# A change to a kernel

A Trainium2 kernel in raw Bass. Each change is traced through the code before it is run; then its result is given, and at the end why.

## The inputs

From the reference program:

~~~python
D_MODEL = 2048
BATCH = 1
SEQ = 256
DEPTH = 2
DEC_BATCH = 8
DEC_SEQ = 8
PAST_LEN = 256
PAGE_SIZE = 128
N_EVEN = (DEPTH + 1) // 2
N_ODD = DEPTH // 2
W_LRU = D_MODEL // 2
H_LRU = 16
BLK_LRU = W_LRU // H_LRU
CONV_LRU = 4
LRU_C = 8.0
H_ATT = 8
DV = (D_MODEL // 2) // H_ATT
DH = DV // 2
W_ATT = H_ATT * DV
W_IN_EVEN = 3 * W_ATT + 2 * W_LRU
W_OUT_EVEN = W_ATT + W_LRU
W_SC = D_MODEL
SC_CONV = 3
D_FF = 4 * D_MODEL
ROPE_THETA = 10000.0
RMS_EPS = 1e-6
Q_BLOCK = 128
NEG_INF = -1e30
kernel_name = "hybrid_rglru_diffattn_shortconv_decode_step"
~~~

The reference program's inputs, by name, type and shape:

~~~text
x_prompt: float32 [1, 256, 2048]
x_sample: float32 [8, 8, 2048]
cache_k: float32 [1, 20, 128, 8, 128]
cache_v: float32 [1, 20, 128, 8, 128]
state_lru_h: float32 [1, 8, 1024]
state_lru_conv: float32 [1, 8, 3, 1024]
state_sconv: float32 [1, 8, 2, 2048]
page_table: int32 [8, 2]
c_prompt: float32 [1, 2048]
c_sample: float32 [8, 2048]
norm_mix: float32 [2, 2048]
norm_mlp: float32 [2, 2048]
ada_mix_w: float32 [2, 2048, 6144]
ada_mix_b: float32 [2, 6144]
ada_mlp_w: float32 [2, 2048, 6144]
ada_mlp_b: float32 [2, 6144]
mlp_w1: float32 [2, 2048, 8192]
mlp_w2: float32 [2, 8192, 2048]
w_in_even: float32 [1, 2048, 5120]
w_out_even: float32 [1, 2048, 2048]
lru_conv_w: float32 [1, 4, 1024]
lru_conv_b: float32 [1, 1024]
lru_wa: float32 [1, 16, 64, 64]
lru_ba: float32 [1, 16, 64]
lru_wx: float32 [1, 16, 64, 64]
lru_bx: float32 [1, 16, 64]
lru_lam: float32 [1, 1024]
q_norm: float32 [1, 64]
k_norm: float32 [1, 64]
lambda_q1: float32 [1, 64]
lambda_k1: float32 [1, 64]
lambda_q2: float32 [1, 64]
lambda_k2: float32 [1, 64]
subln: float32 [1, 128]
w_in_odd: float32 [1, 2048, 6144]
sconv_w: float32 [1, 3, 2048]
w_out_odd: float32 [1, 2048, 2048]
~~~

## The kernel

This version passes the check below. Parts that the changes do not touch are left out, as marked.

~~~python
from contextlib import ExitStack, contextmanager
import numpy as np
import concourse.bass as bass
from concourse import mybir
F32 = mybir.dt.float32
F32R = mybir.dt.float32r
I32 = mybir.dt.int32
ALU = mybir.AluOpType
ACT = mybir.ActivationFunctionType
AX_X = mybir.AxisListType.X
P = 128
D = 2048
KT = D // P
SEQ, NB, DS = 256, 8, 8
TS = NB * DS
T = SEQ + TS
NC = 1 + NB
# ... lines 18 to 20 left out
FF = 8192
BLOCKS = FF // D
PAST, PAGE = 256, 128
PAGES = PAST // PAGE
SLOTS = 4
COLS = 256
GCOLS = 512
WIDE = 6
FIRST = 7
NARROW = 4
LATE = 7
# ... lines 32 to 44 left out
NVEC = _n
# ... lines 46 to 95 left out
        self.base, self.off = 0, 0
# ... lines 97 to 99 left out
    def up(self, n=1):
        self.off += n
        return self.now
@contextmanager
def looped(eng, lo, hi, per):
    if hi - lo == 1:
        yield lo
        return
    before = [(t, t.base, t.off) for t in per]
    with eng.Fori(lo, hi) as i:
        for t, base, off in before:
            t.base, t.off = base + i * per[t], off - lo * per[t]
        yield i
    for t, base, off in before:
        added = t.off - (off - lo * per[t])
        assert added == per[t], f"a turn adds {added}, not {per[t]}"
        t.base, t.off = base, off + (hi - lo) * per[t]
def trunk_kernel(nc, A, O):
    with ExitStack() as ctx:
# ... lines 119 to 125 left out
        def at(name, offset, shape, dt=F32):
            return nc.alloc_sbuf_tensor_at(name, shape, dt, offset=offset)
# ... lines 128 to 131 left out
        TILE = 4 * T
        xT = new("xT", [P, KT, T])
        RH = region(2 * KT * TILE)
        h_hi = at("h_hi", RH, [P, KT, T], F32R)
        h_lo = at("h_lo", RH + KT * TILE, [P, KT, T], F32R)
        RU = region(2 * KT * TILE)
        u_hi = at("u_hi", RU, [P, KT, T], F32R)
        u_lo = at("u_lo", RU + KT * TILE, [P, KT, T], F32R)
        raw = new("raw", [P, SLOTS, 4, COLS])
        RW = region(2 * 4 * SLOTS * 4 * COLS)
        w_hi = at("w_hi", RW, [P, SLOTS, 4, COLS], F32R)
        w_lo = at("w_lo", RW + 4 * SLOTS * 4 * COLS, [P, SLOTS, 4, COLS], F32R)
# ... lines 144 to 176 left out
        RM = region(14848)
        tmp4 = at("tmp4", RM + 4608, [P, 2, 4, T])
        mtmp = at("mtmp", RM + 4608, [P, 2, 2, T])
# ... lines 180 to 220 left out
        mm = ctx.enter_context(nc.psum_tensor("mm", [P, 3, 2, 512], F32))
        aux = ctx.enter_context(nc.psum_tensor("aux", [P, 2, 512], F32))
        acc = aux[:, 1, :]
        acc_gate = mm[:, 2, 1, :]
# ... lines 225 to 230 left out
        late_slot = [late_rows[:, n] for n in range(LATE - 2)] + [second_row, narrow_row]
        def C(name, rows=P):
# ... lines 233 to 250 left out
        hi_ready, lo_ready = sems("hi_ready lo_ready")
        chunk_used = sems("chunk_used")
        pair_free = sems("pair_free")
        relu_out = sems("relu_out")
# ... lines 255 to 257 left out
        late_in = [sem(f"late_in{s}") for s in range(LATE)]
        late_used = sem("late_used")
        narrow_in, second_in = sem("narrow_in"), sem("second_in")
# ... lines 261 to 275 left out
        u_val, u_hi_ready, u_ready = sems("u_val u_hi_ready u_ready")
# ... lines 277 to 292 left out
        st_rowT, st_row = sems("st_rowT st_row")
# ... lines 294 to 296 left out
        def slab(W, row, col):
            def at_chunk(s):
                return W[row + 512 * s:row + 512 * (s + 1), bass.ds(col, COLS)].rearrange("(k p) n -> p k n", p=P)
            return at_chunk
# ... lines 301 to 306 left out
        ADA = [A["ada_mix_w"][0], A["ada_mlp_w"][0], A["ada_mix_w"][1], A["ada_mlp_w"][1]]
        ADA_B = [ROW["ada_mix_b"], ROW["ada_mlp_b"], ROW["ada_mix_b"] + 48, ROW["ada_mlp_b"] + 48]
        GAIN = [ROW["norm_mix"], ROW["norm_mlp"], ROW["norm_mix"] + KT, ROW["norm_mlp"] + KT]
        MOD_READY = [8, 15, 21, 21]
        H_READY = [0, 10, 16, 22]
        UNITS = [(0, 1), (1, 1), (2, 2), (4, 4), (8, 4), (12, 4)]
        X_READY = [1, 9, 41, 49, 81]
# ... lines 314 to 319 stand in the diff
        @block.sync
        def _(sp):
            K, KW, KN = Tally(), Tally(), Tally()
            def load(src):
                slot = K.off % SLOTS
                if not (isinstance(K.now, int) and K.now < SLOTS):
                    sp.wait_ge(lo_ready, K.now - 3)
                sp.dma_start(raw[:, slot, :, :], src).then_inc(landed[slot], 16)
                K.up()
            def load_quad(src):
                for s in range(SLOTS):
                    load(src(s))
            def ada_first(n):
                slot = n % FIRST
                if n >= FIRST:
                    sp.wait_ge(first_used, n - (FIRST - 1))
                sp.dma_start(first_slot(n), ada_slab(ADA[0], n % 8, OPENING[n // 8] * GCOLS)
                             ).then_inc(first_in[slot], 16)
            def ada_wide(a, part, first=0, last=KT):
                for n in range(first, last):
                    slot = KW.now % WIDE
                    if KW.now >= WIDE:
                        sp.wait_ge(wide_used, KW.now - (WIDE - 1))
                    sp.dma_start(wide_slot[slot], ada_rows(ADA[a], P * n, part)).then_inc(wide_in[slot], 16)
                    KW.up()
            def part_rows(W1_sources, a, part, row):
                for n in range(4):
                    sp.wait_ge(narrow_used, KN.now - 1)
                    into, landed_in = ((narrow_row, narrow_in), (second_row, second_in))[n % 2]
                    sp.dma_start(into, ada_rows(ADA[a], row + P * n, part)).then_inc(landed_in, 16)
                    KN.up()
                    for src in W1_sources[2 * n - 2:2 * n + 2] if n % 2 else ():
                        load(src)
            def ada_narrow(a, g, tiles):
                if not (isinstance(KN.now, int) and KN.now == 0):
                    sp.wait_ge(narrow_used, KN.now)
                sp.dma_start(narrow[:, :, :], ada_burst(ADA[a], tiles[0], g * GCOLS)).then_inc(narrow_in, 16)
# ... lines 357 to 400 left out
            sp.wait_ge(first_used, 80 - 80 % FIRST)
# ... lines 402 to 409 left out
            sp.wait_ge(narrow_used, KN.now)
            ada_wide(1, 1, 1, 2)
            sp.wait_ge(chunk_used, 80)
# ... lines 413 to 417 left out
            def late_row(n):
                if n >= LATE:
                    sp.wait_ge(late_used, n - (LATE - 1))
                rows = ada_rows(ADA[2], P * n, 0) if n < KT else ada_rows(ADA[2], P * (n - KT + 2), 1)
                sp.dma_start(late_slot[n % LATE], rows).then_inc(late_in[n % LATE], 16)
            for c in range(8, 32):
                if c == 10:
                    sp.wait_ge(h_ready, 10)
                    sp.wait_ge(wide_used, KW.now)
                for n in LATE_ROWS.get(c, ()):
                    late_row(n)
                load(slab(A["w_out_even"][0], 0, c // 4 * COLS)(c % 4))
            def side_by_side(W, row, col, half, apart=COLS):
# ... lines 431 to 436 stand in the diff
                W1, W2 = mlp_weights(layer)
                with looped(sp, 0, KT // 4, {K: 8}) as j:
                    for half in range(2):
                        load_quad(side_by_side(W1, 0, b * D + j * (2 * COLS), half))
                with looped(sp, 0, KT // 2, {K: 4}) as j:
                    load_quad(inward(W2, b, j))
            def feed_with_ada(b, a, part, after, first=False):
                W1, W2 = mlp_weights(0)
                def turn(first, second, *where):
                    part_rows([f(s) for f in (first, second) for s in range(SLOTS)], *where)
                if first:
# ... lines 448 to 477 stand in the diff
            stores = [0]
            def store(dst, src):
                pool.dma_start(dst, src).then_inc(stored, 16)
                stores[0] += 1
            pool.dma_start(ptab[:, :], A["page_table"].rearrange("(o a) c -> o (a c)", o=1)).then_inc(tab_in, 16)
# ... lines 483 to 529 left out
            for k in range(4):
                cols = slice(512 * k, 512 * k + 512)
# ... lines 532 to 537 left out
        def _(act):
            K, G, U, AG, AF, AN = Tally(), Tally(), Tally(), Tally(), Tally(), Tally()
            N = [0]
            fn = nc.scalar.activation
            def split(n=4):
                for _ in range(n):
                    slot = K.off % SLOTS
                    act.wait_ge(landed[slot], (K.now - slot) * 4 + 16)
                    if not (isinstance(K.now, int) and K.now < SLOTS):
                        act.wait_ge(chunk_used, K.now - 3)
                    fn(w_hi[:, slot], raw[:, slot], ACT.Copy).then_inc(hi_ready, 1)
                    K.up()
            def multiplied(ahead=4):
                act.wait_ge(chunk_used, K.now - ahead)
# ... lines 552 to 630 left out
            def prompt(n, u):
                first, count = UNITS[u]
# ... lines 633 to 637 left out
            def high(n, u):
                first, count = UNITS[u]
# ... lines 640 to 654 left out
            def first_high(n):
                act.wait_ge(h_scaled, 6 * n + 1)
                fn(h_hi[:, 0, 0:SEQ], tmp4[:, 0, 0, 0:SEQ], ACT.Identity, bias=mod[:, n, 0, 0:1]).then_inc(h_prompt, 1)
                act.wait_ge(h_val, 6 * n + 1)
                fn(h_hi[:, 0, SEQ:T], tmp4[:, 0, 0, SEQ:T], ACT.Copy).then_inc(h_hi_ready, 1)
# ... lines 660 to 672 left out
                N[0] += 1
            def rounds(n):
                with looped(act, 0, n, {K: 4}):
                    split()
            def out_rows(k):
# ... lines 678 to 689 stand in the diff
                        hidden(0, i * 4, ahead=2)
                        split(3)
                        hidden(1, i * 4 + 2)
                    if ahead:
                        rounds(8)
# ... lines 695 to 701 stand in the diff
                else:
                    with looped(act, 0, 4, {K: 8, U: 2}) as i:
                        split(5)
                        hidden(0, i * 4, ahead=2)
                        split(3)
# ... lines 707 to 720 left out
            for p in range(4):
# ... lines 722 to 727 left out
                if p == 0:
                    logarithm()
                    act.dma_start(const[:, far], A["const"][:, far]).then_inc(in_far, 16)
# ... lines 731 to 762 left out
            for i in range(17):
# ... lines 764 to 775 left out
                if i != 8:
                    n = i if i < 8 else i - 1
                    tok, cols = (vtok, ktok)[n // 8], slice((n % 8) * P, (n % 8) * P + P)
# ... lines 779 to 875 left out
            fn(lrow[:, 0:512], mm[0:36, 2, 0, :], ACT.Copy)
            fn(lrow[:, 512:1024], aux[0:36, 0, :], ACT.Copy).then_inc(l_row, 1)
            rounds(5)
            split(2)
            norm()
# ... lines 881 to 894 stand in the diff
            for n in range(2):
                fn(srow_out[:, 512 * n:512 * n + 512], aux[0:18, n, :], ACT.Copy)
                last_copy = fn(srow_out[:, 1024 + 512 * n:1536 + 512 * n], mm[0:18, 2, n, :], ACT.Copy)
            last_copy.then_inc(st_row, 1)
            rounds(6)
# ... lines 900 to 904 left out
        def _(dve):
            K, G, U, steps = Tally(), Tally(), Tally(), Tally()
            G.off = 2
            N = [0]
# ... lines 909 to 912 left out
            def settle():
                dve.wait_ge(vec_steps, steps.now)
            def split(n=4):
                for _ in range(n):
                    slot = K.off % SLOTS
                    dve.wait_ge(hi_ready, K.now + 1)
                    v.tensor_tensor(w_lo[:, slot], raw[:, slot], w_hi[:, slot].bitcast(F32), ALU.subtract
                                    ).then_inc(lo_ready, 1)
                    K.up()
            def multiplied(ahead=4):
                dve.wait_ge(chunk_used, K.now - ahead)
# ... lines 924 to 957 left out
            AG, AT, X, R, SQ = Tally(), Tally(), Tally(), Tally(), Tally()
# ... lines 959 to 1215 left out
            def outward(n, squares=True, mid=None):
                per = {K: 8, G: 2, X: 2, steps: 2}
# ... lines 1218 to 1249 left out
            def out_rows(k):
                for tt, rows in ((0, P), (2, TS)):
                    dve.wait_ge(yt_t, 3 * k + tt + 1)
                    v.tensor_copy(ytok[0:rows, tt, 512 * k:512 * k + 512], out_bank(tt)[0:rows, :]).then_inc(y_rows, 1)
            def mlp(n, last, parts=False):
                def hidden(r, j):
                    R.up()
                    dve.wait_ge(relu_out, R.now)
                    v.tensor_tensor(mtmp[:, r], mtmp[:, r], mtmp[:, r], ALU.mult).then_inc(u_val, 1)
                    U.up()
# ... lines 1260 to 1271 stand in the diff
                        NU.up(4)
                    if ahead:
                        outward(n, squares, (lambda: ada_part(2, 2, acc_gate, narrow_used, NU.now)) if gate else None)
                    else:
                        for j in range(7):
                            if j in OUT_AFTER:
                                split(2)
                                out_rows(OUT_AFTER[j])
                                split(2)
                            else:
                                split()
                            residual(j % 2, 2 * j, n)
                        residual(1, 14, n, ahead=0)
# ... lines 1285 to 1296 stand in the diff
            NU = Tally()
            def project(r, j, ahead=4):
                multiplied(ahead)
                v.tensor_copy(pj[:, bass.ds(j, 2), :], mm[:, r, :, 0:T]).then_inc(pair_free, 1)
                G.up()
            def conv_and_gelu(i):
                gate = pj[:, bass.ds(i * 2 + 24, 2), :]
# ... lines 1304 to 1321 left out
                def gelu(n):
# ... lines 1323 to 1326 left out
                    elif n == 2:
                        v.tensor_tensor(g_tmp[:, :, :], g_tmp[:, :, :], gate, ALU.mult).then_inc(g_poly, 1)
# ... lines 1329 to 1452 left out
            def s_columns(b):
                now, before = 8 * (b % 4), 8 * ((b - 1) % 4)
# ... lines 1455 to 1481 left out
            def low(n, turn):
                first = 4 * n if n < 2 else 16 + 4 * n
                dve.wait_ge(y_hi, turn)
                v.tensor_tensor(h_lo[:, 4 * n:4 * n + 4, :], pj[:, first:first + 4, :],
                                h_hi[:, 4 * n:4 * n + 4, :].bitcast(F32), ALU.subtract).then_inc(h_ready, 1)
# ... lines 1487 to 1490 left out
            def samples_back():
                dve.wait_ge(s_back, 1)
                for n in range(4):
                    rows, cols = slice(4 * (n % 2), 4 * (n % 2) + 4), slice(SEQ + 32 * (n // 2), SEQ + 32 * (n // 2) + 32)
# ... lines 1495 to 1516 left out
            with looped(dve, 1, 3, {K: 8, G: 2, X: 2, SQ: 2, steps: 4}) as i:
# ... lines 1518 to 1520 left out
                residual(1, i * 4 + 2, 0, squares=True)
            ada_part(2, 0, acc, late_used, KT)
            last_pairs(0)
            norm()
            mlp(1, 0, True)
# ... lines 1526 to 1534 stand in the diff
                step(v.tensor_tensor(c_p[:, :, 2:2 + SEQ], mm[:, 1, :, 0:SEQ], mtmp[:, 0, :, 0:SEQ], ALU.mult))
                G.up(2)
                v.tensor_tensor(c_s[:, :, :, 2:2 + DS], mm[:, 1, :, SEQ:T].rearrange("p t (b q) -> p t b q", b=NB),
                                mtmp[:, 0, :, SEQ:T].rearrange("p t (b q) -> p t b q", b=NB), ALU.mult).then_inc(pair_free, 2)
                dve.wait_ge(pair_free, G.now)
# ... lines 1540 to 1542 left out
                dve.wait_ge(u_ready, U.now)
                for k in range(3):
                    if k:
                        settle()
                    for m in range(2):
# ... lines 1548 to 1550 left out
                        if k == 0:
                            v.tensor_scalar(out_p, c_p[:, m, 0:SEQ], w, None, ALU.mult)
                            ins = v.tensor_scalar(out_s, c_s[:, m, :, 0:DS], w, None, ALU.mult)
                        else:
                            v.scalar_tensor_tensor(out_p, c_p[:, m, k:k + SEQ], w, out_p, ALU.mult, ALU.add)
# ... lines 1556 to 1562 stand in the diff
                U.up()
# ... lines 1564 to 1569 stand in the diff
            out_rows(3)
        @block.tensor
        def _(pe):
            K, G, R, F, KF, KW, KN = Tally(), Tally(), Tally(), Tally(), Tally(), Tally(), Tally()
            N = [0]
            def mul(out, lhsT, rhs, first, last):
                return nc.tensor.matmul(out, lhsT, rhs, start=first, stop=last)
            def pair(r, hi, lo, inputs=None, free=None, count=G, before=None, between=None):
                pe.wait_ge(*(free or (pair_free, G.now + 1)))
                for s in range(SLOTS):
                    slot = K.off % SLOTS
                    if before is not None:
                        before(s)
                    pe.wait_ge(lo_ready, K.now + 1)
                    for kk in range(4):
                        k = 4 * s + kk
                        if inputs is not None:
                            inputs(s, kk)
                        for m in range(2):
                            out, cols = mm[:, r, m, 0:T], slice(P * m, P * m + P)
                            mul(out, w_hi[:, slot, kk, cols], hi[:, k, :], k == 0, False)
                            mul(out, w_hi[:, slot, kk, cols], lo[:, k, :], False, False)
                            ins = mul(out, w_lo[:, slot, kk, cols], hi[:, k, :], False, k == KT - 1)
                    ins.then_inc(chunk_used, 1)
                    K.up()
                    if between is not None:
                        between(s)
                count.up()
            def last_pair(r, hi, lo):
                pe.wait_ge(pair_free, G.now + 1)
                for s in range(SLOTS):
                    slot = K.off % SLOTS
                    pe.wait_ge(lo_ready, K.now + 1)
                    for m, kk in ((m, kk) for m in range(2) for kk in range(4)) if s == 3 else (
                            (m, kk) for kk in range(4) for m in range(2)):
                        k = 4 * s + kk
                        out, cols = mm[:, r, m, 0:T], slice(P * m, P * m + P)
# ... lines 1607 to 1614 left out
            def both_pairs(hi, lo, free, inputs=None, count=G, before=None):
                def product(r, k, w, last=False):
                    for m in range(2):
                        out, cols = mm[:, r, m, 0:T], slice(P * m, P * m + P)
                        mul(out, w_hi[:, w, k % 4, cols], hi[:, k, :], k == 0, False)
                        mul(out, w_hi[:, w, k % 4, cols], lo[:, k, :], False, False)
                        ins = mul(out, w_lo[:, w, k % 4, cols], hi[:, k, :], False, k == KT - 1)
                    if last:
                        ins.then_inc(chunk_used, 1)
                done = 0
                if inputs:
                    done = 2
                    for n in range(2):
                        pe.wait_ge(*free[n])
                    if before is not None:
                        before(0)
                    pe.wait_ge(lo_ready, K.now + 2)
                    inputs(0, 0, True)
                    for part in range(2):
                        if part:
                            inputs(0, 0)
                        for r in range(2):
                            w = (K.off + r) % SLOTS
                            for m in range(2):
                                out, cols = mm[:, r, m, 0:T], slice(P * m, P * m + P)
# ... lines 1640 to 1649 left out
                for n in range(done, 2 * SLOTS):
                    r, s, slot = n % 2, n // 2, K.off % SLOTS
                    if n < 2:
                        pe.wait_ge(*free[n])
                    if before is not None:
                        before(n)
                    pe.wait_ge(lo_ready, K.now + 1)
                    for kk in range(4):
                        if inputs and r == 0:
                            inputs(s, kk)
# ... lines 1660 to 1665 stand in the diff
                    pair(1, hi, lo)
                    n -= 2
                if n:
                    with looped(pe, 0, n // 2, {K: 8, G: 2}):
                        pair(0, hi, lo)
# ... lines 1671 to 1674 left out
            def ada_first(count):
                for n in range(KF.now, KF.now + count):
                    slot, c = n % FIRST, n % 8
                    if c == 0 and n:
                        pe.wait_ge(ada_copied, F.now)
                    pe.wait_ge(first_in[slot], 16 * (n // FIRST + 1))
# ... lines 1681 to 1683 left out
            def part_tile(bank, k, row):
                cols = row.rearrange("p (t s i) -> p s t i", s=4, i=32)
                for n in range(4):
                    strip = slice(32 * n, 32 * n + 32)
                    ins = mul(bank[strip, :].rearrange("p (t i) -> p t i", i=32), cs[:, k, :], cols[:, n], k == 0, k == KT - 1)
                return ins
            def ada_wide():
                slot, k = KW.now % WIDE, KW.now % KT
                if k == 0:
                    pe.wait_ge(ada_turned, KW.now // KT + 1)
                pe.wait_ge(wide_in[slot], 16 * (KW.now // WIDE + 1))
                part_tile(acc, k, wide_slot[slot]).then_inc(wide_used, 1)
                KW.up()
            def ada_two(bank, k):
                for n in range(2):
                    pe.wait_ge((narrow_in, second_in)[n], 16 * (IN[n] + 1))
                    part_tile(bank, k + n, (narrow_row, second_row)[n]).then_inc(narrow_used, 1)
                    IN[n] += 1
            def ada_part(bank, k):
                pe.wait_ge(narrow_in, KN.now * 16 + 16)
                part_tile(bank, k, narrow_row).then_inc(narrow_used, 1)
                KN.up()
            def ada_narrow(tiles):
                if tiles[0] == 0 and not (isinstance(F.now, int) and F.now == 0):
                    pe.wait_ge(ada_copied, F.now)
                pe.wait_ge(narrow_in, KN.now * 16 + 16)
# ... lines 1710 to 1719 left out
                    ins = mul(folded[:, NC * t:NC * t + NC], ares[:, P * t:P * t + P], C("fold"), True, True)
                ins.then_inc(fold_done, 1)
            def turn_with_part(hi, lo, bank, first, inputs=None, free=(None, None), count=G, after=None):
                def burst(first):
                    return lambda s: ada_part(bank, first + s // 2) if s % 2 == 0 else None
# ... lines 1725 to 1741 stand in the diff
                def burst(first):
                    return lambda s: ada_narrow(range(first + 2 * s, first + 2 * s + 4)) if s % 2 == 0 else None
                pair(0, hi, lo, inputs, free[0], count, before=burst(0))
                pair(1, hi, lo, None, free[1]() if free[1] else None, count, before=burst(8),
                     between=after or (lambda s: fold() if s == 2 else None))
            def h_inputs(count):
                def wait(s, kk, high=False):
                    if high:
                        pe.wait_ge(h_hi_ready, 6 * H_READY.index(count) + 1)
                    elif s == 0 and kk < 3:
                        pe.wait_ge(h_ready, count + kk + 1)
                    elif kk == 0:
                        pe.wait_ge(h_ready, count + s + 3)
                return wait
            def half_pair(r, s, inside=None):
                slot = K.off % SLOTS
                pe.wait_ge(lo_ready, K.now + 1)
                pe.wait_ge(h_ready, 6 + (s + 2) % 4 + 1)
                for kk in range(4):
                    for m in range(2):
                        out, cols = mm[:, r, m, 0:T], slice(P * m, P * m + P)
# ... lines 1763 to 1768 left out
                ins.then_inc(chunk_used, 1)
# ... lines 1770 to 1785 left out
            def turn(out, in_, rows=P):
                return nc.tensor.transpose(out, in_, const[0:rows, 0:rows])
# ... lines 1788 to 1792 left out
            def x_tiles(half):
                pe.wait_ge(in_x[half], 32)
                for j in range(8 * half, 8 * half + 8):
                    if j >= 4:
                        pe.wait_ge((x_even, x_odd)[j % 2], (j - 4) // 2 + 1)
                    for tt in range(3):
                        rows = P if tt < 2 else TS
# ... lines 1800 to 1814 left out
            for a in range(3):
                rows = min(P, NVEC - P * a)
# ... lines 1817 to 1962 left out
            def s_sums(b):
                pe.wait_ge(s_w, b + 1)
                for k in range(3):
                    rows, at_col = P if k < 2 else TS, 64 * k
                    ins = mul(mm[0:rows, 2, b % 2, at_col:at_col + 64], s_s[:, b % 2, P * k:P * k + rows], C("comb"), True, True)
                ins.then_inc(s_wT, 1)
            def s_values(b):
# ... lines 1970 to 1972 left out
                for half in range(2):
                    for k in range(3):
                        rows = P if k < 2 else TS
# ... lines 1976 to 2007 left out
            pe.wait_ge(pair_free, G.now + 2)
# ... lines 2009 to 2022 left out
            for j in range(LT):
                bank = (mm[0:36, 2, 0, :], aux[0:36, 0, :])[j // 4]
# ... lines 2025 to 2028 left out
            for j in range(1, 6):
                def burst(s):
                    for n in range(4 * j - 4, 4 * j) if s == 0 and j < 5 else ():
                        pe.wait_ge(late_in[n % LATE], 16 * (n // LATE + 1))
                        part_tile(acc, n, late_slot[n % LATE]).then_inc(late_used, 1)
                if j < 5:
                    pair(j % 2, h_hi, h_lo, before=burst)
            last_pair(1, h_hi, h_lo)
            def u_block():
# ... lines 2038 to 2051 stand in the diff
                            pair(r, u_hi, u_lo)
                    if b == BLOCKS - 1:
                        pair(0, u_hi, u_lo)
                        last_pair(1, u_hi, u_lo)
            def out_turns(k):
                pe.wait_ge(x_ready, X_READY[4] - (0, 2, 4, 6)[3 - k])
                if k:
                    pe.wait_ge(y_tok, k)
                    pe.wait_ge(y_rows, 2 * k)
                for tt in range(3):
                    rows = P if tt < 2 else TS
                    for m in range(4):
                        ins = turn(out_bank(tt)[0:rows, P * m:P * m + P], xT[:, 4 * k + m, P * tt:P * tt + rows])
# ... lines 2065 to 2073 stand in the diff
                    if b < BLOCKS - 1:
                        with looped(pe, 1, 4, {K: 8, G: 2}):
                            for r in range(2):
                                pair(r, u_hi, u_lo)
                    else:
                        for j in range(2, 8):
                            pair(j % 2, u_hi, u_lo)
                            if j in OUT_AFTER:
                                out_turns(OUT_AFTER[j])
            UB = Tally()
            IN = [KN.now, 0]
            pe.wait_ge(l_row, 1)
# ... lines 2086 to 2095 stand in the diff
            for j in range(KT):
                bank = aux[0:18, j // 4, :] if j < 8 else mm[0:18, 2, (j - 8) // 4, :]
                ins = turn(bank[:, P * (j % 4):P * (j % 4) + P], stage[:, j, :])
            ins.then_inc(st_rowT, 1)
            pair(1, u_hi, u_lo)
# ... lines 2101 to 2123 left out
def kernel(**inputs):
# ... lines 2125 to 2129 left out
    A = {name: nc.dram_tensor(f"in_{name}", a.shape, mybir.dt.from_np(a.dtype), kind="ExternalInput").ap()
# ... lines 2131 to 2135 left out
~~~

## The check

Each version is built for the chip and then run in the instruction-level simulator with its race detector on. The run must end, and the outputs must be finite and agree with the reference within bounds. A version can fail by a data race, a semaphore race, a deadlock, NaN or inf, wrong values, a read of memory that it has not written, or a refusal by the build. The simulator fills memory that was never written with NaN and refuses most reads of bytes that still belong to an earlier tile.

## Change 1, to the kernel above

~~~diff
--- before.py
+++ after.py
@@ -314,6 +314,7 @@
         OUT_AFTER = {3: 0, 5: 1, 6: 2}
         OPENING = [0, 4, 1, 5, 2, 6, 3, 7, 8, 9]
         BURSTS = [2, 2, 1, 1, 1, 1, 0, 0]
+        FIRST_BLOCK = [(8, 0, 2), (1, 1, 2), (1, 2, 2), (7, 0, 2), (1, 1, 2), (7, 0, 2), (1, 1, 2), (4, 2, 2)]
         LATE_ROWS = {10: [0], 11: [1], 12: [2], 13: [3], 14: [4], 15: [5], 16: [6], 20: [7], 21: [8], 22: [9], 23: [10],
                      24: [11], 25: [12], 26: [13], 27: [14], 28: [15],
                      30: [16], 31: [17]}
@@ -431,6 +432,13 @@
                 return lambda n: slab(W, row, col + n % 2 * apart)(2 * half + n // 2)
             def mlp_weights(layer):
                 return A["mlp_w1"][layer], A["mlp_w2"][layer].rearrange("(b s k p) n -> b s p k n", b=BLOCKS, s=SLOTS, p=P)
+            def three_abreast(W, cols):
+                return [slab(W, 0, c)(q) for q in range(SLOTS) for c in cols]
+            def first_block(W1):
+                out = three_abreast(W1, [n * COLS for n in range(3)])
+                for n in (3, 5):
+                    out += [slab(W1, 0, (n + m) * COLS)(q) for q in range(SLOTS) for m in range(2)]
+                return out + [slab(W1, 0, 7 * COLS)(q) for q in range(SLOTS)]
             def inward(W2, b, j):
                 return lambda s: W2[bass.ds(b, 1), s, :, :, bass.ds(j * COLS, COLS)].rearrange("o p k n -> p (o k) n")
             def feed_forward(layer, b):
@@ -448,30 +456,42 @@
                     for n, (into, landed_in) in enumerate(((narrow_row, narrow_in), (second_row, second_in))):
                         sp.dma_start(into, ada_rows(ADA[a], P * n, part)).then_inc(landed_in, 16)
                         KN.up()
-                    load_quad(side_by_side(W1, 0, 0, 1))
-                    load_quad(side_by_side(W1, 0, 2 * COLS, 0))
-                with looped(sp, 1 if first else 0, 3, {K: 8, KN: 4}) as j:
-                    turn(side_by_side(W1, 0, b * D + j * (2 * COLS), 1), side_by_side(W1, 0, b * D + (j + 1) * (2 * COLS), 0),
-                         a, part, j * (4 * P))
-                turn(side_by_side(W1, 0, b * D + 6 * COLS, 1), inward(W2, b, 0), a, part, 12 * P)
+                    chunks = first_block(W1)
+                    for src in chunks[4:12]:
+                        load(src)
+                    for j in range(1, 3):
+                        part_rows(chunks[4 + 8 * j:12 + 8 * j], a, part, j * (4 * P))
+                    part_rows(chunks[28:32] + [inward(W2, b, 0)(q) for q in range(SLOTS)], a, part, 12 * P)
+                else:
+                    with looped(sp, 0, 3, {K: 8, KN: 4}) as j:
+                        turn(side_by_side(W1, 0, b * D + j * (2 * COLS), 1),
+                             side_by_side(W1, 0, b * D + (j + 1) * (2 * COLS), 0), a, part, j * (4 * P))
+                    turn(side_by_side(W1, 0, b * D + 6 * COLS, 1), inward(W2, b, 0), a, part, 12 * P)
                 turn(inward(W2, b, 1), inward(W2, b, 2), 2, 2, b * (4 * P))
                 with looped(sp, 3, KT // 2, {K: 4}) as j:
                     load_quad(inward(W2, b, j))
                 if after is not None:
                     load_quad(side_by_side(W1, 0, after, 0))
-            load_quad(side_by_side(A["mlp_w1"][0], 0, 0, 0))
+            for src in first_block(A["mlp_w1"][0])[0:4]:
+                load(src)
             sp.wait_ge(late_used, KT)
             feed_with_ada(0, 2, 1, D, True)
             with looped(sp, 1, BLOCKS - 1, {K: 64, KN: 20}) as b:
                 feed_with_ada(b, 3, b - 1, (b + 1) * D)
             feed_with_ada(3, 3, 2, None)
-            with looped(sp, 1, KT // 2 + 1, {K: 12}) as j:
+            for src in three_abreast(A["w_in_odd"][0], (D, 2 * D, 0)):
+                load(src)
+            with looped(sp, 2, KT // 2 + 1, {K: 12}) as j:
                 end = sp.snap(j * COLS)
                 for half in range(2):
                     load_quad(side_by_side(A["w_in_odd"][0], 0, end + (D - COLS), half, D))
                 load_quad(slab(A["w_in_odd"][0], 0, end - COLS))
             matrix(A["w_out_odd"][0], 8)
-            with looped(sp, 0, BLOCKS, {K: 64}) as b:
+            for src in first_block(A["mlp_w1"][1]):
+                load(src)
+            with looped(sp, 0, KT // 2, {K: 4}) as j:
+                load_quad(inward(mlp_weights(1)[1], 0, j))
+            with looped(sp, 1, BLOCKS, {K: 64}) as b:
                 feed_forward(1, b)
         @block.gpsimd
         def _(pool):
@@ -678,12 +698,19 @@
                 act.wait_ge(yt_t, 3 * k + 2)
                 fn(ytok[:, 1, 512 * k:512 * k + 512], out_bank(1), ACT.Copy).then_inc(y_tok, 1)
             def mlp(last):
-                def hidden(r, j, ahead=4):
+                def hidden(r, j, ahead=4, buf=None):
                     multiplied(ahead)
-                    fn(mtmp[:, r], mm[:, r, :, 0:T], ACT.Relu).then_inc(relu_out, 1)
+                    kept = mtmp[:, r if buf is None else buf]
+                    fn(kept, mm[:, r, :, 0:T], ACT.Relu).then_inc(relu_out, 1)
                     act.wait_ge(u_val, U.now + 1)
-                    fn(u_hi[:, bass.ds(j, 2), :], mtmp[:, r], ACT.Copy).then_inc(u_hi_ready, 1)
+                    fn(u_hi[:, bass.ds(j, 2), :], kept, ACT.Copy).then_inc(u_hi_ready, 1)
                     U.up()
+                def first_block():
+                    for p, (n, r, ahead) in enumerate(FIRST_BLOCK):
+                        split(n)
+                        hidden(r, 2 * p, ahead, p % 2)
+                    split(2)
+                    rounds(8)
                 def block_(ahead):
                     with looped(act, 0, 4, {K: 8, U: 2}) as i:
                         split(5)
@@ -695,7 +722,8 @@
                     else:
                         rounds(7)
                         split(2)
-                with looped(act, 0, BLOCKS - 1, {K: 64, U: 8}):
+                first_block()
+                with looped(act, 1, BLOCKS - 1, {K: 64, U: 8}):
                     block_(1)
                 if not last:
                     block_(0)
@@ -881,14 +909,17 @@
             mlp(0)
             norm()
             G.off = 44 + 8 + 32
-            with looped(act, 0, KT // 2, {K: 12, G: 3}) as j:
-                split(5)
+            def conv_pair(j, before, after):
+                split(before)
                 multiplied(2)
                 fn(mtmp[:, 0], mm[:, 0, :, 0:T], ACT.Copy).then_inc(c_copied, 1)
-                split(7)
+                split(after)
                 G.up(3)
                 act.wait_ge(pair_free, G.now + 2)
                 fn(u_hi[:, bass.ds(j * 2, 2), :], mtmp[:, 1], ACT.Copy).then_inc(u_hi_ready, 1)
+            conv_pair(0, 8, 4)
+            with looped(act, 1, KT // 2, {K: 12, G: 3}) as j:
+                conv_pair(j, 5, 7)
             split()
             act.wait_ge(st_rowT, 1)
             act.wait_ge(stored, 128)
@@ -1260,12 +1291,18 @@
                     dve.wait_ge(u_hi_ready, U.now)
                     v.tensor_tensor(u_lo[:, bass.ds(j, 2), :], mtmp[:, r], u_hi[:, bass.ds(j, 2), :].bitcast(F32),
                                     ALU.subtract).then_inc(u_ready, 1)
-                def block_(ahead, part=None, squares=False, gate=False):
-                    with looped(dve, 0, 4, {K: 8, R: 2, U: 2}) as i:
-                        split(5)
-                        hidden(0, i * 4)
-                        split(3)
-                        hidden(1, i * 4 + 2)
+                def block_(ahead, part=None, squares=False, gate=False, first=False):
+                    if first:
+                        for p, (count, _, _) in enumerate(FIRST_BLOCK):
+                            split(count)
+                            hidden(p % 2, 2 * p)
+                        split(2)
+                    else:
+                        with looped(dve, 0, 4, {K: 8, R: 2, U: 2}) as i:
+                            split(5)
+                            hidden(0, i * 4)
+                            split(3)
+                            hidden(1, i * 4 + 2)
                     if part is not None:
                         NU.up(16)
                         ada_part(*part, acc, narrow_used, NU.now)
@@ -1285,12 +1322,13 @@
                 per = {G: 8, R: 8, U: 8, X: 8, steps: 8}
                 if parts:
                     NU.up(22)
-                    block_(1, (2, 1))
+                    block_(1, (2, 1), first=True)
                     with looped(dve, 1, BLOCKS - 1, {K: 64, AG: 1, AT: 1, NU: 20, **per}) as b:
                         block_(1, (3, b - 1))
                     block_(1, (3, 2), squares=True, gate=True)
                 else:
-                    with looped(dve, 0, BLOCKS - last, {K: 64, **per}):
+                    block_(1, first=True)
+                    with looped(dve, 1, BLOCKS - last, {K: 64, **per}):
                         block_(1)
                     if last:
                         block_(0)
@@ -1526,9 +1564,9 @@
             step(v.memset(c_p[:, :, 0:2], 0.0))
             norm()
             Z = Tally()
-            with looped(dve, 0, KT // 2, {K: 12, G: 3, U: 1, steps: 5, Z: 1}) as j:
-                split(8)
-                multiplied()
+            def conv_pair(j, before, before_ahead):
+                split(before)
+                multiplied(before_ahead)
                 Z.up()
                 dve.wait_ge(c_copied, Z.now)
                 step(v.tensor_copy(c_s[:, :, :, 0:2], sc_hist[:, bass.ds(j * 2, 2), :, :]))
@@ -1556,7 +1594,7 @@
                             ins = v.scalar_tensor_tensor(out_s, c_s[:, m, :, k:k + DS], w, out_s, ALU.mult, ALU.add)
                     step(ins)
                 settle()
-                split()
+                split(12 - before)
                 multiplied()
                 G.up()
                 v.tensor_tensor(mtmp[:, 1], mtmp[:, 1], mm[:, 2, :, 0:T], ALU.mult).then_inc(pair_free, 1)
@@ -1564,6 +1602,9 @@
                 dve.wait_ge(u_hi_ready, U.now)
                 v.tensor_tensor(u_lo[:, bass.ds(j * 2, 2), :], mtmp[:, 1], u_hi[:, bass.ds(j * 2, 2), :].bitcast(F32),
                                 ALU.subtract).then_inc(u_ready, 1)
+            conv_pair(0, 10, 3)
+            with looped(dve, 1, KT // 2, {K: 12, G: 3, U: 1, steps: 5, Z: 1}) as j:
+                conv_pair(j, 8, 4)
             outward(2)
             norm()
             mlp(3, 1)
@@ -1660,6 +1701,51 @@
                         product(r, 4 * s + kk, slot, kk == 3)
                     K.up()
                 count.up(2)
+            def three_pairs(hi, lo, free, inputs, count, before=None):
+                def product(r, k, w, last=False):
+                    for m in range(2):
+                        out, cols = mm[:, r, m, 0:T], slice(P * m, P * m + P)
+                        mul(out, w_hi[:, w, k % 4, cols], hi[:, k, :], k == 0, False)
+                        mul(out, w_hi[:, w, k % 4, cols], lo[:, k, :], False, False)
+                        ins = mul(out, w_lo[:, w, k % 4, cols], hi[:, k, :], False, k == KT - 1)
+                    if last:
+                        ins.then_inc(chunk_used, 1)
+                for n in range(2):
+                    pe.wait_ge(*free[n])
+                if before is not None:
+                    before(0)
+                pe.wait_ge(lo_ready, K.now + 2)
+                inputs(0, 0, True)
+                for part in range(2):
+                    if part:
+                        inputs(0, 0)
+                    for r in range(2):
+                        w = (K.off + r) % SLOTS
+                        for m in range(2):
+                            out, cols = mm[:, r, m, 0:T], slice(P * m, P * m + P)
+                            if part:
+                                mul(out, w_hi[:, w, 0, cols], lo[:, 0, :], False, False)
+                            else:
+                                mul(out, w_hi[:, w, 0, cols], hi[:, 0, :], True, False)
+                                mul(out, w_lo[:, w, 0, cols], hi[:, 0, :], False, False)
+                for kk in range(1, 4):
+                    inputs(0, kk)
+                    for r in range(2):
+                        product(r, kk, (K.off + r) % SLOTS, kk == 3)
+                K.up(2)
+                for n in range(2, 3 * SLOTS):
+                    r, q, slot = n % 3, n // 3, K.off % SLOTS
+                    if n == 2:
+                        pe.wait_ge(*free[2])
+                    if before is not None:
+                        before(n)
+                    pe.wait_ge(lo_ready, K.now + 1)
+                    for kk in range(4):
+                        if r == 0:
+                            inputs(q, kk)
+                        product(r, 4 * q + kk, slot, kk == 3)
+                    K.up()
+                count.up(3)
             def pairs(n, hi, lo, inputs=None):
                 if inputs is not None:
                     pair(0, hi, lo, inputs)
@@ -1725,17 +1811,13 @@
                 pair(0, hi, lo, inputs, free[0], count, before=burst(first))
                 pair(1, hi, lo, None, free[1]() if free[1] else None, count, before=burst(first + 2), between=after)
             def turn_with_two(hi, lo, bank, first, inputs=None, free=(None, None), count=G):
-                def burst(first):
-                    return lambda s: ada_two(bank, first) if s == 0 else None
-                pair(0, hi, lo, inputs, free[0], count, before=burst(first))
+                def burst(first, at=0):
+                    return lambda s: ada_two(bank, first) if s == at else None
+                pair(0, hi, lo, inputs, free[0], count, before=burst(first, 1))
                 pair(1, hi, lo, None, free[1]() if free[1] else None, count, before=burst(first + 2))
             def both_with_two(hi, lo, bank, first, free, inputs=None):
                 def burst(n):
-                    if n == 4 and inputs:
-                        for late in (KT, KT + 1):
-                            pe.wait_ge(late_in[late % LATE], 16 * (late // LATE + 1))
-                            part_tile(bank, late - KT + 2, late_slot[late % LATE]).then_inc(late_used, 1)
-                    elif n % 4 == 0:
+                    if n % 4 == 0:
                         ada_two(bank, first + n // 2)
                 both_pairs(hi, lo, free, inputs, R, burst)
             def turn_with_ada(hi, lo, inputs=None, free=(None, None), count=G, after=None):
@@ -2038,14 +2120,34 @@
                 base, off = UB.base, UB.off
                 UB.up(8)
                 return lambda s, kk: pe.wait_ge(u_ready, base + (off + 2 * s + 2)) if kk == 0 else None
+            def first_block(count, rows=None):
+                def at(start):
+                    return None if rows is None else lambda n: rows(start + n)
+                three_pairs(h_hi, h_lo, [(pair_free, G.now + 1), (pair_free, G.now + 2), (pair_free, G.now + 2)],
+                            h_inputs(count), R, at(0))
+                both_pairs(h_hi, h_lo, ((relu_out, R.now - 2), (relu_out, R.now - 1)), None, R, at(12))
+                both_pairs(h_hi, h_lo, ((relu_out, R.now - 1), (relu_out, R.now)), None, R, at(20))
+                pair(2, h_hi, h_lo, None, (relu_out, R.now - 4), R, at(28))
+            def rows_at(n):
+                if n == 4:
+                    for late in (KT, KT + 1):
+                        pe.wait_ge(late_in[late % LATE], 16 * (late // LATE + 1))
+                        part_tile(acc, late - KT + 2, late_slot[late % LATE]).then_inc(late_used, 1)
+                elif n % 4 == 0:
+                    ada_two(acc, n // 2)
             def mlp_with_parts(count):
                 for b in range(BLOCKS):
                     pe.wait_ge(ada_turned, b + 4)
-                    both_with_two(h_hi, h_lo, acc, 0, ((pair_free, G.now + 1), (pair_free, G.now + 2)), b == 0 and h_inputs(count))
-                    for i in range(1, 4):
-                        both_with_two(h_hi, h_lo, acc, 4 * i, ((relu_out, R.now - 1), (relu_out, R.now)))
+                    if b == 0:
+                        first_block(count, rows_at)
+                    else:
+                        both_with_two(h_hi, h_lo, acc, 0, ((pair_free, G.now + 1), (pair_free, G.now + 2)))
+                        for i in range(1, 4):
+                            both_with_two(h_hi, h_lo, acc, 4 * i, ((relu_out, R.now - 1), (relu_out, R.now)))
                     relu = R.now
-                    turn_with_two(u_hi, u_lo, acc_gate, 4 * b, u_block(),
+                    u_inputs = u_block()
+                    turn_with_two(u_hi, u_lo, acc_gate, 4 * b,
+                                  lambda s, kk: pe.wait_ge(relu_out, relu) if (s, kk) == (0, 3) else u_inputs(s, kk),
                                   ((relu_out, relu - 1), lambda: (relu_out, relu)))
                     with looped(pe, 1, 3 if b == BLOCKS - 1 else 4, {K: 8, G: 2}):
                         for r in range(2):
@@ -2065,9 +2167,13 @@
                     ins.then_inc(yt_t, 1)
             def mlp(count):
                 for b in range(BLOCKS):
-                    both_pairs(h_hi, h_lo, ((pair_free, G.now + 1), (pair_free, G.now + 2)), b == 0 and h_inputs(count), R)
-                    with looped(pe, 1, 4, {K: 8, R: 2}):
-                        both_pairs(h_hi, h_lo, ((relu_out, R.now - 1), (relu_out, R.now)), None, R)
+                    if b == 0:
+                        pe.wait_ge(st_row, 1)
+                        first_block(count)
+                    else:
+                        both_pairs(h_hi, h_lo, ((pair_free, G.now + 1), (pair_free, G.now + 2)), None, R)
+                        with looped(pe, 1, 4, {K: 8, R: 2}):
+                            both_pairs(h_hi, h_lo, ((relu_out, R.now - 1), (relu_out, R.now)), None, R)
                     u_inputs = u_block()
                     pair(0, u_hi, u_lo, u_inputs, (relu_out, R.now - 1))
                     pair(1, u_hi, u_lo, None, (relu_out, R.now))
@@ -2086,10 +2192,10 @@
             norm()
             mlp_with_parts(10)
             norm()
-            def three(inputs=None):
-                both_pairs(h_hi, h_lo, ((pair_free, G.now), (pair_free, G.now + 1)), inputs)
+            def three():
+                both_pairs(h_hi, h_lo, ((pair_free, G.now), (pair_free, G.now + 1)))
                 pair(2, h_hi, h_lo, None, (pair_free, G.now))
-            three(h_inputs(16))
+            three_pairs(h_hi, h_lo, [(pair_free, G.now + n) for n in range(3)], h_inputs(16), G)
             with looped(pe, 1, KT // 2, {K: 12, G: 3}):
                 three()
             pair(0, u_hi, u_lo, lambda s, kk: pe.wait_ge(u_ready, 32 + 2 * s + 2) if kk == 0 else None)
~~~

### Trace

1. The hunks in order.
 - Constants: `FIRST_BLOCK`, eight (splits, bank r, ahead) entries.
 - SP: `three_abreast` and `first_block`, for a new chunk order through `raw` and `landed`. The row loads on `narrow_in`/`second_in` are regrouped, and the first odd turn and layer 1's first block are peeled.
 - ACT: `hidden` gains `buf`, with new `first_block` and `conv_pair(j, before, after)`. These touch `mtmp`, `mm[:, 0..2]`, `relu_out`, `u_hi` and `c_copied`.
 - DVE: `block_(first=True)` and `conv_pair(j, before, before_ahead)`.
 - PE: `three_pairs` and `first_block` now put `mm[:, 2]` into the MLP. `rows_at` is new, `turn_with_two` takes its first burst at s=1, and there is a `st_row` wait.

2. Chunk counts. SP `first_block` gives 12 + 8 + 8 + 4 = 32, covering columns 0-2, (3,4), (5,6) and 7. PE consumes 12 + 8 + 8 + 4. ACT and DVE split 8+1+1+7+1+7+1+4 = 30, then 2, so 32. ACT adds `rounds(8)`, making 64 as `{K: 64}` expects. Layer 0 loads four chunks before `wait_ge(late_used, KT)`, then `chunks[4:12]`, `[12:20]`, `[20:28]` and `[28:32]` with inward 0. The order within three abreast is q outer, column inner; PE uses `r, q = n % 3, n // 3`. These match.

3. Does each `multiplied(ahead)` wait for the right chunk? ACT enters four ahead: in the old loop 4+5-2 = 7 was bank 0's last of eight.
 - p=0: 12-2 = 10; bank 0's last chunk is n=9. p=1: 13-2 = 11. p=2: 14-2 = 12.
 - p=3: 21-2 = 19, where chunks 12..19 alternate and r=0 ends at index 18. p=4: 20.
 - p=5: 29-2 = 27. p=6: 28. p=7: 34-2 = 32, from bank 2.

 Each relu reads a finished bank while PE writes other banks. `mm` gives each (r, m) its own 2 KiB bank, so these accesses do not collide.

4. Does PE overwrite a bank before its relu? Let R be r0 at entry. After `three_pairs` R is r0+3, and the waits r0+1 and r0+2 cover p0 (bank 0) and p1 (bank 1). Next R is r0+5, and r0+4 and r0+5 cover p3 and p4. At r0+7 the last pair waits `R.now - 4` = r0+3, which is p2, the earlier user of bank 2. The tuples are evaluated before `count.up`. The u pass then waits r0+7 for bank 0 (p5) and r0+8 for bank 1 (p6).

5. `mtmp` has two halves: can the relu of p=2 overwrite `mtmp[:, 0]` while DVE still subtracts p=0? `chunk_used >= 12` alone does not order this, since DVE does its twelfth split before hidden 0. But ACT finished hidden 1 through `act.wait_ge(u_val, U.now + 1)`. That increment comes from DVE's square for p=1, issued after p=0's subtract, and the PSUM page of the Trainium skill describes VectorE's queue as strict FIFO with updates on completion. So the subtract has read its bytes. The same chain serves p=3 to p=7, where the halves are p % 2 on both engines (p=7: bank 2, half 1). `mtmp` overlaps `tmp4`; p=0 follows ten chunks, and chunk 9 passed `inputs(3, 0)`, hence `h_ready` count+6.

6. Row schedule in layer 0. PE `rows_at`: n=0 takes k=0,1; n=4 the late rows 2,3; n=8, 12, 16, 20, 24, 28 take 4, 6, 8, 10, 12, 14 with their successors. `three_pairs` calls `before` at 0 and 2..11, the two `both_pairs` at 12..19 and 20..27, `pair` at 28..31, so no multiple of four is missed. SP loads rows 4,5 after chunk 11, then chunks 12-15, rows 6,7, and so on.
 Can they lock? Chunk 11's load needs `lo_ready >= 8`, met with four chunks used; PE waits for rows 4,5 only before chunk 8. Rows 6,7 follow chunk 15, needing `lo_ready >= 12`, which DVE reaches before hidden 0. Rows 14,15 follow chunk 31, needing 28; DVE reaches 29 before hidden 5. ACT's index 20 split needs 17 used chunks, but PE's chunk 16 needs DVE's seven-split run, which follows hidden 2, only through index 16, and ACT's index 16 split needs 13 used chunks. No cycle appears.

7. `acc_gate` is `mm[:, 2, 1, :]`, and pair 7's relu reads that bank. Does the first gate tile clobber it? The burst now runs at s=1. Before it, s=0 reaches kk=3, where the lambda waits `relu_out >= relu`, all eight. `u_inputs` only acts at kk=0, so the replacement loses nothing. Rows for that burst are loaded after chunk 35, needing `lo_ready >= 32`, while PE sits before chunk 33, so there is no lock. Later blocks use only banks 0 and 1, leaving the sixteen-tile accumulation alone.

8. `three_pairs` arithmetic. Part 0 multiplies w_hi·hi with start True and w_lo·hi for k=0 after `lo_ready >= K+2`; part 1 adds the lo term after `inputs(0, 0)`; kk=1..3 follow with `chunk_used` on the last. At n=2 bank 2 starts with `k == 0`. The final k=15 falls at q=3 for every r. All three product terms are present.

9. Odd layer, first turn. ACT 4+8-2 = 10 covers bank 0, then 4 more splits make 12. DVE 4+10-3 = 11 covers bank 1, and `split(12 - before)` = 2 gives 16-4 = 12. DVE's fourteenth split needs ACT's indices 12 and 13, issued after `c_copied` with 9 and 10 chunks used; PE needs only `lo_ready` 12. Slot 1's `w_lo` rewrite is behind ACT's wait for 10 used chunks through `hi_ready`. Columns (D, 2D, 0) equal the old j=1. The loops from 1 (SP from 2) subtract `lo * per` correctly, at K 12, G 3, U 1 and Z 1.

10. First use of `mm[:, 2]`. For the odd layer, thresholds G, G+1, G+2 equal the old three; `mlp_with_parts` reads its gate in DVE `outward`, before the norm that produces h. For MLP 1, `srow_out` reads `mm[0:18, 2, n]`, and the added `pe.wait_ge(st_row, 1)` orders that; ACT's `last_copy` precedes its own MLP, so it cannot lock. For MLP 0, `pe.wait_ge(l_row, 1)` stands earlier, covering half 0. Whether `norm` keeps a value in bank 2 while later h tiles are formed lies in left-out lines, a real remaining doubt because bank 2 now starts once the first four h tiles are ready.

11. DVE tallies: R and U rise by eight inside `hidden`, K by 32 plus `outward`. Layer 1 peels `block_(1, first=True)` and runs blocks 1 and 2 before `block_(0)`. ACT peels likewise. SP's 32 + 8×4 = 64 chunks agree. New operands are the same engines on the same memories.

12. No printed line yields a fault. The riskiest access is the gate tile in `mm[:, 2, 1]` behind pair 7, closed by `pe.wait_ge(relu_out, relu)` at (0, 3). The unseen norm is the chief reservation. A pass is expected.

Verdict before the run: it passes the check (chance of passing: 82 in 100).

### Result

The version passed the check. It also gave the right result on a Trainium2 chip.

## Why change 1 passed

A near version failed with a data race:

~~~text
PsumBankConflict: PSUM bank conflict (core 0): Activation READ(mm) and the earlier PE WRITE(mm) both use PSUM bank 5, partitions 0-31, and nothing orders them: the earlier instruction is PE instruction #4785 and engine Activation is only synchronized with PE instructions through #4784.
Prior Instruction I-13552 :  PE Matmult wait:S[narrow_in]>=512 out=[dt.float32@mm_set+2560:[[3072, 32], [1, 512]]] in=[dt.float32@narrow_57_set:[[2048, 128], [128, 16], [1, 32]], dt.float32@cs_85_set:[[512, 128], [1, 32]]] start_tensor_calc=True stop_tensor_calc=False tile_size=(128, 32) tile_position=(0, 0) 
[cut]
~~~

From that version to this one:

~~~diff
--- before.py
+++ after.py
@@ -711,5 +711,5 @@
                         hidden(r, 2 * p, ahead, p % 2)
                     split(2)
-                    rounds(7)
+                    rounds(8)
                 def block_(ahead):
                     with looped(act, 0, 4, {K: 8, U: 2}) as i:
@@ -1566,6 +1566,6 @@
             Z = Tally()
             def conv_pair(j, before, before_ahead):
-                split(8)
-                multiplied()
+                split(before)
+                multiplied(before_ahead)
                 Z.up()
                 dve.wait_ge(c_copied, Z.now)
@@ -1595,5 +1595,5 @@
                     step(ins)
                 settle()
-                split()
+                split(12 - before)
                 multiplied()
                 G.up()
@@ -1812,7 +1812,7 @@
                 pair(1, hi, lo, None, free[1]() if free[1] else None, count, before=burst(first + 2), between=after)
             def turn_with_two(hi, lo, bank, first, inputs=None, free=(None, None), count=G):
-                def burst(first):
-                    return lambda s: ada_two(bank, first) if s == 0 else None
-                pair(0, hi, lo, inputs, free[0], count, before=burst(first))
+                def burst(first, at=0):
+                    return lambda s: ada_two(bank, first) if s == at else None
+                pair(0, hi, lo, inputs, free[0], count, before=burst(first, 1))
                 pair(1, hi, lo, None, free[1]() if free[1] else None, count, before=burst(first + 2))
             def both_with_two(hi, lo, bank, first, free, inputs=None):
@@ -2146,5 +2146,7 @@
                             both_with_two(h_hi, h_lo, acc, 4 * i, ((relu_out, R.now - 1), (relu_out, R.now)))
                     relu = R.now
-                    turn_with_two(u_hi, u_lo, acc_gate, 4 * b, u_block(),
+                    u_inputs = u_block()
+                    turn_with_two(u_hi, u_lo, acc_gate, 4 * b,
+                                  lambda s, kk: pe.wait_ge(relu_out, relu) if (s, kk) == (0, 3) else u_inputs(s, kk),
                                   ((relu_out, relu - 1), lambda: (relu_out, relu)))
                     with looped(pe, 1, 3 if b == BLOCKS - 1 else 4, {K: 8, G: 2}):
~~~

It could most easily have broken at the gate tile. `acc_gate = mm[:, 2, 1, :]` starts at element 2·1024 + 512 = 2560 of `mm`, bank 5. This change makes the eighth pair of the first block end in `mm[:, 2]`, where ACT's `hidden` for p=7 reads it with Relu.

The near version let `turn_with_two` issue the gate `part_tile` at `s == 0`, right behind that pair. The highest relu wait before it was `(relu_out, relu - 1)`, which does not cover the eighth relu. The message fits: the PE write goes to `mm_set+2560` from `narrow`, and ACT is synchronized through #4784, one instruction short of #4785. The part shown does not name ACT's instruction; of the printed ACT reads of `mm[:, 2, 1]`, only the p=7 relu falls at this point.

Here `burst(first, 1)` moves the tile behind chunk s=0, and `pe.wait_ge(relu_out, relu)` at (0, 3) makes PE wait for all eight relus first. Before the change the MLP's pairs used `mm[:, 0]` and `mm[:, 1]` only, so s=0 was safe.

The rule comes from the message and from the PSUM page of the Trainium skill: two engines on one bank and quadrant must be ordered.

The near version's other differences, `rounds(7)` and the ignored `before`, are not named by its message; their effect is not run.

The trace in hindsight. Step 7 decided it: it asked whether the gate tile clobbers pair 7's bank and closed this with the wait at (0, 3), the order the near version lacked. Steps 2 and 9 also check the split counts that the near version got wrong; the counts of step 3 are the same in both versions. Recounted, 4+30-2 = 32 for p=7, 4+10-3 = 11 and 16-4 = 12 hold.



Step 10 left open whether `norm` still holds bank 2; those lines are left out, and the pass settles it for the simulator's schedule, with a right result on the chip as well. Its placing of DVE's gate read in `outward`, and of ACT's copies ahead of its MLP, also leans on partly left-out lines.

To carry over. When a change gives a PSUM bank a new use, find the next PE write into that bank and check that it waits for the last ACT or DVE read, not merely for the read of another bank.
